# A change to a kernel

A Trainium2 kernel in raw Bass. Each change is traced through the code before it is run; then its result is given, and at the end why.

## The inputs

From the reference program:

~~~python
D_MODEL = 1024
BATCH = 1
SEQ = 256
DEPTH = 1
MOBA_HEADS = 8
MOBA_HEAD_DIM = 64
MOBA_WIDTH = MOBA_HEADS * MOBA_HEAD_DIM
MOBA_BLOCK = 256
MOBA_TOPK = 3
MOBA_QCHUNK = 16
HGRN_HEADS = 4
HGRN_EXPAND = 128
HGRN_HEAD_DIM = 128
HGRN_WIDTH = HGRN_HEADS * HGRN_EXPAND
HGRN_CHUNK = 64
IN_SIZES = (MOBA_WIDTH, MOBA_WIDTH, MOBA_WIDTH,
            HGRN_WIDTH, HGRN_WIDTH, HGRN_WIDTH, HGRN_WIDTH,
            D_MODEL, D_MODEL)
IN_COLS = sum(IN_SIZES)
PEER_HEADS = 8
PEER_NKEYS = 128
PEER_EXPERTS = PEER_NKEYS * PEER_NKEYS
PEER_KEY_DIM = 128
PEER_HALF = PEER_KEY_DIM // 2
PEER_TOPK = 16
PEER_TOKEN_CHUNK = 512
DEEPNORM_ALPHA = (2.0 * DEPTH) ** 0.25
DEEPNORM_BETA = (8.0 * DEPTH) ** -0.25
LN_EPS = 1e-5
RMS_EPS = 1e-6
kernel_name = "hybrid_moba_hgrn2_peer_deepnorm_adaln"
F32 = jnp.float32
_drawn_inputs = setup_inputs
def setup_inputs(seed: int = 0) -> dict:
    key = jax.random.key(seed)
    ks = jax.random.split(key, 20)
    D, L = D_MODEL, DEPTH
    n = jax.random.normal
    return {
        'x': n(ks[0], (BATCH, SEQ, D), F32),
        'c': n(ks[1], (BATCH, D), F32),
        'w_ada': n(ks[2], (L, D, 6 * D), F32) * (0.5 * D ** -0.5),
        'b_ada': n(ks[3], (L, 6 * D), F32) * 0.01,
        'w_in': n(ks[4], (L, D, IN_COLS), F32) * D ** -0.5,
        'w_branch_a': n(ks[5], (L, MOBA_WIDTH, D), F32) * (MOBA_WIDTH ** -0.5 * DEEPNORM_BETA),
        'w_branch_b': n(ks[6], (L, HGRN_WIDTH, D), F32) * (HGRN_WIDTH ** -0.5 * DEEPNORM_BETA),
        'w_out': n(ks[7], (L, D, D), F32) * (D ** -0.5 * DEEPNORM_BETA),
        'hgrn_lb': 1.0 + 0.1 * n(ks[8], (L + 1, HGRN_WIDTH), F32),
        'hgrn_norm_g': 1.0 + 0.01 * n(ks[9], (L, HGRN_WIDTH), F32),
        'ln1_g': 1.0 + 0.01 * n(ks[10], (L, D), F32),
        'ln1_b': 0.01 * n(ks[11], (L, D), F32),
        'peer_wq': n(ks[12], (L, D, PEER_HEADS * PEER_KEY_DIM), F32) * D ** -0.5,
        'peer_subkeys': n(ks[13], (L, PEER_HEADS, 2, PEER_NKEYS, PEER_HALF), F32) * PEER_HALF ** -0.5,
        'peer_u': n(ks[14], (L, PEER_EXPERTS, D), F32) * D ** -0.5,
        'peer_v': n(ks[15], (L, PEER_EXPERTS, D), F32) * DEEPNORM_BETA,
        'ln2_g': 1.0 + 0.01 * n(ks[16], (L, D), F32),
        'ln2_b': 0.01 * n(ks[17], (L, D), F32),
    }
def setup_inputs(seed=0):
    import zlib
    import numpy as np
    out = dict(_drawn_inputs(seed))
    spreads = {}
    factors = {'b_ada': 5.304,
     'hgrn_lb': 23.841,
     'hgrn_norm_g': 200.0,
     'ln1_g': 66.909,
     'ln1_b': 66.349,
     'ln2_g': 194.414,
     'ln2_b': 188.271,
     'w_branch_a': 2.78}
    for name, (base, spread) in spreads.items():
        noise = np.random.default_rng([zlib.crc32(name.encode()), seed]).standard_normal(out[name].shape)
        drawn = base * np.exp(spread * noise) if base else spread * noise
        out[name] = __import__('jax').numpy.asarray(drawn.astype(out[name].dtype))
    for name, factor in factors.items():
        out[name] = (out[name] * factor).astype(out[name].dtype)
    return out
~~~

## The kernel

This version passes the check below. Parts that the changes do not touch are left out, as marked.

~~~python
from contextlib import ExitStack
import concourse.bass as bass
from concourse import mybir
P = 128
F32 = mybir.dt.float32
F32R = mybir.dt.float32r
U32 = mybir.dt.uint32
I32 = mybir.dt.int32
ALU = mybir.AluOpType
ACT = mybir.ActivationFunctionType
AX = mybir.AxisListType.X
T = 256
TT = T // P
D = 1024
KC = D // P
# ... lines 16 to 20 left out
NK = 128
# ... lines 22 to 29 left out
BRANCH, WOUT, WQ, NA = 22, 26, 30, 34
NATURAL = set(range(HI, HI + 2)) | set(range(HGATE, HGATE + 2)) | set(range(VA, VA + 2)) | set(range(WOUT, WQ))
DVE_EVAC = set(range(HQ, HQ + 2)) | set(range(HGATE, HGATE + 2)) | set(range(BRANCH, WQ))
NG = NK // 2
RING = 4
FIRST = 6
FW = 256 * FIRST
UP = 2 * (NA - FIRST)
VP = UP + NK
SCORES_AFTER = (4, 8, 11, 14)
POOL_PIECES = 26
EXP_AFTER = (12, 36)
NORMAL_AT = 74
INDEX_AFTER = 38
# ... lines 44 to 49 stand in the diff
    return sum(1 for p in OH_AT if p // 2 <= g)
ADA_W, ADA_SLOTS = 1024, 4
ADA_TILES = 3 * KC
CHUNK_SLOTS = 3
GT2_ROW, GT2_LOAD, GT2_SUM, GT2_ADD = 60, 70, 72, 112
def ada_tile(t):
    half, k = (t % 2, t // 2) if t < 2 * KC else (2, t - 2 * KC)
    return half // 2, k, half
# ... lines 58 to 65 left out
def ada_at(b):
# ... lines 67 to 73 left out
    assert first >= ADA_TILES
    return out
def layer(nc, xT_d, x_d, c_d, ada1_d, w_ada_d, b_cols_d, b_ada_d, w1_d, ws_d, lb_d, norm_g_d, ln1_g_d, ln1_b_d, ln1_cols_d,
          keys_d, u_d, v_d, ln2_g_d, ln2_b_d, x1_d, gates_d, out_d):
    with ExitStack() as ctx:
        base = nc.sbuf_base + (-nc.sbuf_base) % 64
        def sb(name, at, shape, dt=F32):
            return nc.alloc_sbuf_tensor_at(name, [P] + list(shape), dt, offset=base + 4 * at)
        def sem(name):
            return ctx.enter_context(nc.semaphore(name))
        raw = sb("raw", 0, [RING, 1024])
        w_hi = sb("w_hi", 4096, [RING, 1024], F32R)
# ... lines 86 to 91 stand in the diff
            at = small_at[0]
            small_at[0] += -(-n // 8) * 8
            assert small_at[0] <= AR
            return sb(name, at, [n], dt)
        ident = small("ident", P)
        iota = small("iota", P)
        c_col = small("c_col", KC)
        c_sig = small("c_sig", KC)
# ... lines 100 to 175 left out
        R0 = AR + 32768
        s_cut = sb("s_cut", R0 + 256, [2, NK])
        cand = sb("cand", R0 + 512, [TOPK, TOPK])
        c_cut = sb("c_cut", R0 + 768, [TOPK * TOPK])
        eq = sb("eq", R0 + 1024, [2, TOPK, TOPK])
        top_v = sb("top_v", R0 + 1536, [2, TOPK])
        top_i = sb("top_i", R0 + 1568, [2, TOPK], U32)
        pos = sb("pos", R0 + 1632, [TOPK], U32)
        posf = sb("posf", R0 + 1680, [2, TOPK])
        best = [sb("best0", R0 + 1712, [PH, TOPK]), sb("best1", R0 + 2816, [PH, TOPK])]
        ij = [sb("ij0", R0 + 1840, [2, PH, TOPK]), sb("ij1", R0 + 2560, [2, PH, TOPK])]
        gate = [sb("gate0", AR + 126 * T, [PH, TOPK]), sb("gate1", R0 + 2432, [PH, TOPK])]
        place = sb("place", AR + 127 * T, [PH, TOPK], I32)
        place_f = sb("place_f", R0 + 2096, [PH, TOPK])
        zero = sb("zero", AR + 35328, [ZERO])
        W = sb("W", AR, [NK, T])
        oh_i = [sb(f"oh_i{k}", AR + 32768 + 1024 * k, [4, P]) for k in range(2)]
        oh_j = [sb(f"oh_j{k}", AR + 32768 + 1024 * k + 512, [4, P]) for k in range(2)]
        ws_hi = sb("ws_hi", AR + 32768, [RING, T], F32R)
# ... lines 195 to 200 stand in the diff
        gt2_b = sb("gt2_b", E0 + 2048, [D])
        ln2_g = sb("ln2_g", E0 + 3072, [D])
        ln2_b = sb("ln2_b", E0 + 4096, [D])
        z2 = sb("z2", E0 + 5120, [TT, D])
        ln1_g = sb("ln1_g", E0 + 7168, [D])
        ln1_b = sb("ln1_b", E0 + 8192, [D])
        ada2 = [sb(f"ada2_{s}", AR + 12288 + 1024 * s, [D]) for s in range(2)]
        gt2_acc = [sb(f"gt2_acc{s}", AR + 10240 + 1024 * s, [D]) for s in range(2)]
        def bank(name):
            return ctx.enter_context(nc.psum_tensor(name, [P, 512], F32))
        pw = [bank("pw0"), bank("pw1")]
        pv = [bank("pv0"), bank("pv1")]
        px = [bank("px0"), bank("px1"), bank("px2"), bank("px3")]
        p1 = [pw[1], pv[0], pv[1], px[1], px[2], px[3]]
# ... lines 215 to 220 stand in the diff
        top_b = pv[0][:, P:P + TOPK]
        top_f = pv[0][:, P + TOPK:P + 3 * TOPK].rearrange("p (a k) -> p a k", a=2)
        pos2 = pv[0][:, P + 3 * TOPK:P + 5 * TOPK].bitcast(U32).rearrange("p (a k) -> p a k", a=2)
        raw_landed = [sem(f"raw_landed{s}") for s in range(RING)]
        hi_ready, lo_ready = sem("hi_ready"), sem("lo_ready")
        neg_ready, lo_added = sem("neg_ready"), sem("lo_added")
        piece_used = sem("piece_used")
# ... lines 228 to 267 left out
        xn_ready = [sem(f"xn_ready{t}") for t in range(TT)]
        h2f_act_ready = sem("h2f_act_ready")
        h2_hi_ready, h2_lo_ready = sem("h2_hi_ready"), sem("h2_lo_ready")
        x1_spilled = sem("x1_spilled")
        out_done = sem("out_done")
        score_done, score_used = sem("score_done"), sem("score_used")
        best_ready, gate_exp, gate_ready = sem("best_ready"), sem("gate_exp"), sem("gate_ready")
        zero_ready, zero_landed = sem("zero_ready"), sem("zero_landed")
# ... lines 276 to 281 stand in the diff
        wsplit_hi, wsplit_lo = sem("wsplit_hi"), sem("wsplit_lo")
        end_landed, y_done = sem("end_landed"), sem("y_done")
        x1_back = sem("x1_back")
        var2_ready, std2_ready, rstd_ready, shift_ready, zn_ready, z2_scaled = (sem(s) for s in (
            "var2_ready", "std2_ready", "rstd_ready", "shift_ready", "zn_ready", "z2_scaled"))
        z2_ready = sem("z2_ready")
        block = ctx.enter_context(nc.Block())
        def piece_src(m):
            if m < UP:
                return ws_d[m // 2][:, (m % 2) * 1024:(m % 2 + 1) * 1024]
            src, r = (u_d, m - UP) if m < VP else (v_d, m - VP)
            return src[r // 2][:, (r % 2) * 1024:(r % 2 + 1) * 1024]
        @block.sync
        def _(sp):
# ... lines 296 to 341 left out
            for b in range(FIRST + 2, NA):
# ... lines 343 to 352 left out
                if b == WQ:
                    sp.wait_ge(keys_cleared, 1)
                    for half in range(2):
                        q = slice(half * DH, (half + 1) * DH)
# ... lines 357 to 362 left out
            for m in range(UP, VP + NK):
# ... lines 364 to 372 left out
                if GT2_LOAD <= r < GT2_LOAD + 4 * KC and (r - GT2_LOAD) % 4 == 0:
                    k = (r - GT2_LOAD) // 4
                    if k == 0:
                        sp.wait_ge(piece_used, VP + GT2_ROW)
# ... lines 377 to 379 left out
            for half in range(2):
                q = slice(half * 512, (half + 1) * 512)
# ... lines 382 to 389 left out
        def _(pool):
# ... lines 391 to 403 left out
            nc.gpsimd.affine_select(out=ident[:, :], in_=ident[:, :], compare_op=ALU.not_equal, fill=1.0,
                                    base=0, pattern=[[-1, P]], channel_multiplier=1).then_inc(consts, 1)
            link(nc.gpsimd.iota(dist[:, 0:P].bitcast(I32), pattern=[[-1, P]], base=0, channel_multiplier=1))
            link(nc.gpsimd.iota(dist[:, P:3 * P].bitcast(I32), pattern=[[-1, 2 * P]], base=P, channel_multiplier=1))
            link(nc.gpsimd.tensor_copy(dist[:, :], dist[:, :].bitcast(I32)))
            link(nc.gpsimd.affine_select(out=dist[:, 0:P], in_=dist[:, 0:P], compare_op=ALU.is_ge, fill=FAR,
                                         base=0, pattern=[[-1, P]], channel_multiplier=1))
            nc.gpsimd.affine_select(out=dist[:, P:3 * P], in_=dist[:, P:3 * P], compare_op=ALU.is_ge, fill=FAR,
                                    base=P, pattern=[[-1, 2 * P]], channel_multiplier=1).then_inc(consts, 1)
            link(nc.gpsimd.iota(token[:, :].bitcast(I32), pattern=[[0, 1]], base=0, channel_multiplier=1))
            nc.gpsimd.tensor_copy(token[:, :], token[:, :].bitcast(I32))
            link(nc.gpsimd.iota(iota[:, :].bitcast(I32), pattern=[[1, P]], base=0, channel_multiplier=0))
# ... lines 416 to 429 left out
            nc.gpsimd.affine_select(out=aT[:, :, :, :].rearrange("p a h t -> p (a h) t"),
                                    in_=aT[:, :, :, :].rearrange("p a h t -> p (a h) t"),
                                    compare_op=ALU.is_ge, fill=0.0, base=0,
# ... lines 433 to 439 left out
            pool.dma_start(w_lo[:, ADDED % RING], piece_src(ADDED), accum_op=ALU.add).then_inc(lo_added, 16)
# ... lines 441 to 444 left out
            pool.wait_ge(lo_ready, lo_count(UP - 1))
            for m in range(UP, UP + POOL_PIECES):
# ... lines 447 to 449 left out
            for h in range(PH):
                if h:
                    pool.wait_ge(scattered, 16 * TOPK * h)
                for k in range(TOPK):
                    nc.gpsimd.indirect_dma_start(gates_d, bass.IndirectOffsetOnAxis(ap=place[:, h, k:k + 1], axis=0),
                                                 gate[0][:, h, k:k + 1], None, compute_op=ALU.add).then_inc(scattered, 16)
            pool.wait_ge(piece_used, VP + E_ROWS)
# ... lines 457 to 465 left out
            for half in range(2):
                q = slice(half * 512, (half + 1) * 512)
# ... lines 468 to 470 left out
                nc.gpsimd.tensor_tensor(z2[:, 0, q], z2[:, 0, q], ln2_b[:, q], ALU.add).then_inc(z2_scaled, 1)
            pool.wait_ge(zn_ready, 3)
            nc.gpsimd.tensor_tensor(z2[:, 1, 0:512], z2[:, 1, 0:512], ln2_b[:, 0:512], ALU.add).then_inc(z2_scaled, 1)
        @block.scalar
        def _(act):
            def copy(out, in_, **kw):
                return nc.scalar.activation(out, in_, ACT.Copy, **kw)
            def split_hi(m):
                act.wait_ge(raw_landed[m % RING], 16 * (m // RING + 1))
                if m >= RING:
                    act.wait_ge(piece_used, m - RING + 1)
                if m == ADDED:
                    copy(w_lo[:, m % RING], raw[:, m % RING], scale=-1.0).then_inc(neg_ready, 1)
                copy(w_hi[:, m % RING], raw[:, m % RING]).then_inc(hi_ready, 1)
            def take_query(r):
                act.wait_ge(piece_used, used(WQ + r))
                copy(qpT[:, 2 * r:2 * r + 2], pw[r % 2][:, :].rearrange("p (c t) -> p c t", c=2)).then_inc(act_took, 1)
# ... lines 488 to 493 left out
            def split_hi1(c):
                act.wait_ge(raw1_landed[c % CHUNK_SLOTS], 16 * (c // CHUNK_SLOTS + 1))
                if c == 0:
                    q = slice(0, FW // 2)
                    copy(hi1[0][:, q], raw1[0][:, q]).then_inc(hi1_ready, 1)
                    act.wait_ge(raw1_head_landed, 16)
                    q = slice(FW // 2, FW)
                    copy(hi1[0][:, q], raw1[0][:, q]).then_inc(hi1_ready, 1)
# ... lines 502 to 504 left out
                copy(hi1[c % 2][:, :], raw1[c % CHUNK_SLOTS][:, :]).then_inc(hi1_ready, 1)
# ... lines 506 to 514 left out
            for c in range(KC):
# ... lines 516 to 521 left out
                for out in (a_hi, xT):
# ... lines 523 to 529 left out
            def split_block(b):
                split_hi(2 * (b - FIRST))
                split_hi(2 * (b - FIRST) + 1)
            split_block(FIRST)
            split_block(FIRST + 1)
            for e in range(FIRST):
                src = acc_bank(e)
                act.wait_ge(first_done, e + 1)
                r = e % 2
                if e < HQ:
                    nc.scalar.activation(lf[:, r * 512:(r + 1) * 512], src[:, :], ACT.Sigmoid).then_inc(act_took, 1)
                elif e < HI:
                    nc.scalar.activation(qh[:, r * 512:(r + 1) * 512], src[:, :], ACT.Sigmoid).then_inc(sig_done, 1)
                else:
                    copy(vh[:, :, r * 256:(r + 1) * 256], src[:, :].rearrange("p (a n) -> p a n", a=TT)).then_inc(act_took, 1)
            for b in range(FIRST + 2, NA):
# ... lines 546 to 549 left out
                if e != WOUT + 3:
                    act.wait_ge(piece_used, used(e))
                if VA <= e < VA + 2:
                    r = e - VA
                    copy(va[:, :, r * 256:(r + 1) * 256], pw[s][:, :].rearrange("p (a n) -> p a n", a=TT)).then_inc(act_took, 1)
                if HGATE <= e < HGATE + 2:
                    r = e - HGATE
                    nc.scalar.activation(sgh[:, :, r * 256:(r + 1) * 256], pw[s][:, :].rearrange("p (a n) -> p a n", a=TT),
                                         ACT.Sigmoid).then_inc(sig_done, 1)
                for lo, dst, scale in ((QA, qT, DH ** -0.5), (KA, kT, 1.0)):
                    if lo <= e < lo + 2:
                        r = e - lo
                        copy(dst[:, 2 * r:2 * r + 2], pw[s][:, :].rearrange("p (c t) -> p c t", c=2), scale=scale) \
                            .then_inc(act_took, 1)
                for lo, dst in ((GA, sig_a), (GB, sig_b)):
                    if lo <= e < lo + 4:
                        r = e - lo
                        copy(dst[:, 2 * r:2 * r + 2], pw[s][:, :].rearrange("p (c t) -> p c t", c=2)).then_inc(act_took, 1)
# ... lines 568 to 579 left out
                if b == 14:
                    for t, src in enumerate((px[3], pv[0])):
# ... lines 582 to 584 left out
                        for c in range(2):
                            q = slice(c * CH, (c + 1) * CH)
                            last = copy(aT[q, t, :, c * CH:(c + 1) * CH],
                                        src[q, :].rearrange("p (h t) -> p h t", h=HG)[:, :, c * CH:(c + 1) * CH])
                        last.then_inc(aT_copied, 1)
                if b == 15:
                    for t, src in enumerate((pv[1], px[3])):
                        act.wait_ge(kl_done, t + 1)
                        copy(kl_nat[:, t], src[:, :].rearrange("p (h t) -> p h t", h=HG)).then_inc(kl_ready, 1)
                if b == 19:
                    for t, src in enumerate((px[3], pv[0])):
                        act.wait_ge(o_done, t + 1)
                        copy(o_nat[:, t], src[:, :]).then_inc(o_copied, 1)
                h = b - 13
                if 0 <= h < HEADS:
                    act.wait_ge(s_max, h + 1)
                    x = h % 2
                    for t, q in enumerate((slice(0, P), slice(P, 3 * P))):
# ... lines 603 to 607 left out
                if 0 <= h < HEADS:
# ... lines 609 to 611 left out
                    copy(pT[:, :], px[1][:, 0:3 * P]).then_inc(pT_ready, 1)
# ... lines 613 to 615 left out
                for h in range(1, HEADS, 2):
                    if b == h + 15:
                        act.wait_ge(pv_done, h + 1)
                        copy(yaT[:, h // 2], px[2][:, 0:T]).then_inc(ya_copied, 1)
                if b == 21:
                    for t, src in enumerate((pv[1], px[3])):
                        act.wait_ge(ybT_done, t + 1)
                        last = copy(y_hi[:, 4:8, t * P:(t + 1) * P], src[:, :].rearrange("p (h t) -> p h t", h=HG))
                    last.then_inc(act_hi, 1)
                if b == 22:
                    act.wait_ge(ya_copied, HEADS // 2)
                    copy(y_hi[:, 0:4], yaT[:, :, :]).then_inc(act_hi, 1)
# ... lines 628 to 632 left out
                if BRANCH <= e < BRANCH + 4:
                    r = e - BRANCH
                    act.wait_ge(mix_ready, r + 1)
                    copy(m_hi[:, 2 * r:2 * r + 2], mix[:, :].rearrange("p (c t) -> p c t", c=2)).then_inc(m_hi_ready, 1)
# ... lines 637 to 639 left out
                if e == WOUT + 3:
# ... lines 641 to 648 left out
                    def h2_hi(t, half):
                        q = slice(half * 4, half * 4 + 4)
                        copy(a_hi[:, q, t * P:(t + 1) * P], h2f[:, q, t * P:(t + 1) * P]).then_inc(h2_hi_ready, 1)
                    root(0)
                    act.wait_ge(shift1_ready, 1)
                    for half in range(2):
                        q = slice(half * 512, (half + 1) * 512)
# ... lines 656 to 678 left out
            split_hi(UP)
            split_hi(UP + 1)
            split_hi(UP + 2)
            take_query(3)
            split_hi(UP + 3)
            def split_w(v):
                act.wait_ge(w_gated, v + 1)
                if v >= RING:
                    act.wait_ge(piece_used, VP + v - RING + 1)
                copy(ws_hi[:, v % RING], W[:, v]).then_inc(wsplit_hi, 1)
            def take_upper(n):
                act.wait_ge(oh_used, n + 1)
# ... lines 691 to 696 stand in the diff
                if g == NG - 1:
# ... lines 698 to 723 stand in the diff
            nc.scalar.activation(warm[:, :], ones_col[:, :], ACT.Sqrt)
            for t in range(TT):
                act.wait_ge(var2_ready, t + 1)
                nc.scalar.activation(std[:, t:t + 1], std[:, t:t + 1], ACT.Sqrt).then_inc(std2_ready, 1)
                if t == 0:
                    act.wait_ge(shift_ready, 1)
                    for half in range(2):
                        nc.scalar.activation(z2[:, 0, half * 512:(half + 1) * 512], px[half][:, :], ACT.Identity,
                                             scale=rstd[:, 0:1], bias=shift[:, :]).then_inc(zn_ready, 1)
                else:
                    act.wait_ge(rstd_ready, 1)
                    copy(z2[:, 1, 0:512], px[2][:, :], scale=rstd[:, 1:2]).then_inc(zn_ready, 1)
        @block.tensor
        def _(pe):
# ... lines 738 to 743 left out
            def weights(m):
                return w_hi[:, m % RING], w_lo[:, m % RING]
            def columns_piece(m, out, act_chunk=0, chunks=KC, cols=P, halves=None, x_hi=a_hi, x_lo=a_lo):
                hi, lo = (w.rearrange("p (k c) -> p k c", k=chunks) for w in weights(m))
                if halves is not None:
                    for half in range(2):
                        pe.wait_ge(h2_lo_ready, 2 * half + 2)
                        last = three(out, [(hi[:, k], lo[:, k], a_hi[:, k], a_lo[:, k])
                                           for k in range(half * KC // 2, (half + 1) * KC // 2)], start=half == 0, stop=half == 1)
                    last.then_inc(piece_used, 1)
                    return
                for c in range(cols // P):
                    q = slice(c * P, (c + 1) * P)
                    last = three(out[:, c * T:(c + 1) * T],
                                 [(hi[:, k, q], lo[:, k, q], x_hi[:, act_chunk + k], x_lo[:, act_chunk + k])
                                  for k in range(chunks)])
                last.then_inc(piece_used, 1)
            def rows_piece(b, h, x_hi, x_lo, late=False):
                hi, lo = (w.rearrange("p (k c) -> p k c", k=KC // 2) for w in weights(2 * (b - FIRST) + h))
                for t in range(TT):
                    q = slice(t * P, (t + 1) * P)
                    for ks in (range(2), range(2, 4)):
                        if late and t == 0 and ks[0]:
                            pe.wait_ge(m_lo_ready, 4)
                        last = three(pw[b % 2][:, t * T:(t + 1) * T],
                                     [(x_hi[:, 4 * h + k, q], x_lo[:, 4 * h + k, q], hi[:, k], lo[:, k]) for k in ks],
                                     start=h == 0 and t == 0 and ks[0] == 0, stop=h == 1 and t == 1 and ks[0] == 2)
                last.then_inc(piece_used, 1)
            def rows_block(b, x_hi, x_lo):
                for t, bk in enumerate((pw[b % 2], pv[b % 2])):
                    q = slice(t * P, (t + 1) * P)
                    for h in range(2):
                        hi, lo = (w.rearrange("p (k c) -> p k c", k=KC // 2) for w in weights(2 * (b - FIRST) + h))
                        last = three(bk[:, 0:256], [(x_hi[:, 4 * h + k, q], x_lo[:, 4 * h + k, q], hi[:, k], lo[:, k])
                                                    for k in range(KC // 2)], start=h == 0, stop=h == 1)
                        if t:
                            last.then_inc(piece_used, 1)
# ... lines 781 to 799 left out
            def first_block(b, c):
                hi, lo = (w[c % 2][:, 256 * b:256 * (b + 1)] for w in (hi1, lo1))
                for s in range(2):
                    q = slice(s * P, (s + 1) * P)
                    pair = (a_hi[:, c, q], a_lo[:, c, q], hi, lo) if b in NATURAL else (hi[:, q], lo[:, q], a_hi[:, c], a_lo[:, c])
# ... lines 805 to 821 left out
            def after(b):
                if b == 12:
                    pe.wait_ge(qk_ready, 2)
                    pe.wait_ge(act_took, evac_count(HI + 1))
                    for t, dst in enumerate((px[3], pv[0])):
                        for h in range(HG):
                            q = slice(h * T + t * P, h * T + (t + 1) * P)
                            last = nc.tensor.matmul(dst[:, h * P:(h + 1) * P], k_e[:, q], q_e[:, q], start=True, stop=True)
                        last.then_inc(aT_done, 1)
                if b == 13:
                    for t, dst in enumerate((pv[1], px[3])):
                        if t:
                            pe.wait_ge(aT_copied, 1)
                        for h in range(HG):
                            q = slice(h * T + t * P, h * T + (t + 1) * P)
                            last = nc.tensor.transpose(dst[:, h * P:(h + 1) * P], k_l[:, q], ident[:, :])
                        last.then_inc(kl_done, 1)
                if b in (14, 15):
                    for n in ((0,) if b == 14 else (1, 2)):
                        dst = (pv[0], pv[1], px[3])[n]
# ... lines 842 to 845 left out
                        t, q = n // 2, slice((n % 2) * CH, (n % 2 + 1) * CH)
# ... lines 847 to 850 left out
                if b == 17:
                    pe.wait_ge(aT_ready, 1)
                    pe.wait_ge(state_ready, 3)
                    for t, dst in enumerate((px[3], pv[0])):
                        for h in range(HG):
                            o = slice(h * P, (h + 1) * P)
                            for c in range(2):
                                n, r = 2 * t + c, slice(c * CH, (c + 1) * CH)
# ... lines 859 to 865 left out
                if 0 <= h < HEADS:
# ... lines 867 to 869 left out
                    r = slice((h % 2) * DH, (h % 2 + 1) * DH)
# ... lines 871 to 880 left out
                def values(h):
# ... lines 882 to 885 left out
                    o, v = slice((h % 2) * DH, (h % 2 + 1) * DH), slice(h * DH, (h + 1) * DH)
# ... lines 887 to 892 left out
                if b == 19:
                    pe.wait_ge(yb_ready, 1)
                    for t, dst in enumerate((pv[1], px[3])):
# ... lines 896 to 910 left out
            for b in range(FIRST, NA):
                for h in range(2):
# ... lines 913 to 927 left out
                    if b < BRANCH and b not in NATURAL:
                        columns_piece(m, pw[b % 2][:, h * T:(h + 1) * T])
# ... lines 930 to 932 left out
                    elif b in NATURAL:
                        if b == WOUT:
                            pe.wait_ge(m_lo_ready, 2 + h)
                        x_hi, x_lo = (a_hi, a_lo) if b < BRANCH else (m_hi, m_lo)
                        rows_piece(b, h, x_hi, x_lo, late=b == WOUT and h == 1)
                    elif b < WOUT:
# ... lines 939 to 942 left out
                        columns_piece(m, (pw, pv)[h][b % 2], act_chunk=HG * h, chunks=HG, cols=2 * P,
                                      x_hi=y_hi, x_lo=y_lo)
                    else:
                        if b == WQ and h == 0:
                            transposed_x1()
                        columns_piece(m, pw[b % 2][:, h * T:(h + 1) * T], halves=2 if b == WQ and h == 0 else None)
                after(b)
            def scores(n):
                t, c = divmod(n, PH // 2)
# ... lines 952 to 959 left out
            def u_piece(g, e):
                m = UP + 2 * g + e
                pe.wait_ge(lo_ready, lo_count(m))
                if e == 0:
                    if g < 2:
                        pe.wait_ge(act_took, evac_count(WQ + 2 + g))
                    elif g - 2 < GA_U:
# ... lines 967 to 973 stand in the diff
                    last = nc.tensor.transpose(pv[1][:, a * P:(a + 1) * P], src.rearrange("p h k -> p (h k)"), ident[:, :])
                last.then_inc(idxT_done, 1)
            def one_hots(n):
                pe.wait_ge(oh_ready, n + 1)
                if n >= 4:
                    pe.wait_ge(g_lower_taken, n - 3)
                    pe.wait_ge(g_upper_taken, n - 3)
# ... lines 981 to 987 left out
            for g in range(NG):
                for e in range(2):
                    u_piece(g, e)
                    if 2 * g + e in OH_AT:
                        one_hots(OH_AT.index(2 * g + e))
                if g in SCORES_AFTER:
                    scores(4 + SCORES_AFTER.index(g))
                if g == INDEX_AFTER:
                    transposed()
            def v_part(v, t, halves=(0, 1)):
                m = VP + v
                hi, lo = weights(m)
                q = slice(t * P, (t + 1) * P)
                for x, (l, r) in enumerate(((ws_hi, hi), (ws_hi, lo), (ws_lo, hi))):
# ... lines 1002 to 1010 left out
            for v in range(NK - RING):
# ... lines 1012 to 1014 left out
                last.then_inc(piece_used, 1)
                if v == GT2_ADD:
                    pe.wait_ge(gt2_summed, KC)
                    for half in range(2):
                        for s in range(2):
                            last = nc.tensor.matmul(pw[half][:, :], ones_pp[:, :], gt2_acc[s][:, half * 512:(half + 1) * 512],
# ... lines 1021 to 1033 left out
        def _(dve):
# ... lines 1035 to 1046 left out
            def sum_ada(t):
# ... lines 1048 to 1055 left out
                else:
                    ins = v.scalar_tensor_tensor(a, ada[:, t % ADA_SLOTS], sc_col[:, k:k + 1], a, ALU.mult, ALU.add)
                ins.then_inc(ada_done, 1)
            def split_lo1(c):
                if c == 0:
                    for h in range(2):
                        q = slice(h * FW // 2, (h + 1) * FW // 2)
# ... lines 1063 to 1071 left out
            def sum_part(c, ks):
# ... lines 1073 to 1075 left out
                for k in ks:
                    if c >= 2 and k < 2:
                        continue
# ... lines 1079 to 1083 left out
                    else:
# ... lines 1085 to 1088 left out
                        ins = v.scalar_tensor_tensor(a, ada1[s][:, k], sc_col[:, k:k + 1], a, ALU.mult, ALU.add)
# ... lines 1090 to 1093 left out
                    if k == KC - 1:
                        dve.wait_ge(halves_ready, 2 * c + 2)
                        v.tensor_tensor(part[c % 2][:, 0], part[c % 2][:, 0], part[c % 2][:, 1], ALU.add).then_inc(part_ready, 1)
            def h_lo(c):
                dve.wait_ge(h_hi_ready, c + 1)
                v.tensor_tensor(a_lo[:, c], xT[:, c], a_hi[:, c].bitcast(F32), ALU.subtract).then_inc(h_lo_ready, 1)
# ... lines 1100 to 1106 left out
            link(v.tensor_tensor(lb_max[:, :], lb_e[:, 0:HG], lb_e[:, HG:2 * HG], ALU.add))
            link(v.reciprocal(lb_max[:, :], lb_max[:, :]))
            link(v.tensor_tensor(lb_col[:, :], lb_e[:, 0:HG], lb_max[:, :], ALU.mult))
            v.tensor_scalar(om_lb[:, :], lb_col[:, :], -1.0, 1.0, ALU.mult, ALU.add)
# ... lines 1111 to 1113 left out
            v.tensor_scalar(b_cols[:, :].rearrange("p (k s) -> p k s", s=2)[:, :, 1],
                            b_cols[:, :].rearrange("p (k s) -> p k s", s=2)[:, :, 1], 1.0, None, ALU.add).then_inc(b_cols_ready, 1)
# ... lines 1116 to 1126 left out
            for b in range(FIRST, NA):
                h = b - 13
                if 0 <= h < HEADS:
# ... lines 1130 to 1135 left out
                    link(v.scalar_tensor_tensor(prob[:, x], dist[:, :], -(2.0 ** (-8.0 * (h + 1) / HEADS)), px[0][:, 0:3 * P],
                                                ALU.mult, ALU.add))
# ... lines 1138 to 1142 left out
                if BRANCH <= e < BRANCH + 4:
                    q = slice(2 * (e - BRANCH), 2 * (e - BRANCH) + 2)
                    dve.wait_ge(gates_ready, 1)
                    dve.wait_ge(piece_used, used(e, 0))
                    v.tensor_tensor(br_a[:, :], pw[s][:, :], sig_a[:, q].rearrange("p c t -> p (c t)"), ALU.mult)
# ... lines 1148 to 1151 left out
                if b == FIRST + 1:
                    for r in range(2):
                        q = slice(r * 512, (r + 1) * 512)
                        dve.wait_ge(sig_done, r + 1)
                        v.tensor_tensor(qh[:, q], acc_bank(HQ + r)[:, :], qh[:, q], ALU.mult).then_inc(dve_took, 1)
                if HGATE <= e < HGATE + 2:
# ... lines 1158 to 1160 left out
                    v.tensor_tensor(d, pw[s][:, :].rearrange("p (a n) -> p a n", a=TT), d, ALU.mult).then_inc(dve_took, 1)
                if b == FIRST + 1:
                    dve.wait_ge(act_took, evac_count(HF + 1))
                    dve.wait_ge(first_done, FIRST)
                    for c in range(HG):
                        q = slice(c * T, (c + 1) * T)
                        last = v.tensor_scalar(lf[:, q], lf[:, q], om_lb[:, c:c + 1], lb_col[:, c:c + 1], ALU.mult, ALU.add)
                    link(last)
                    v.tensor_scalar(kh[:, :], lf[:, :], -1.0, 1.0, ALU.mult, ALU.add).then_inc(f_ready, 1)
                if b == 8:
                    dve.wait_ge(lf_ready, 1)
                    dve.wait_ge(consts, 5)
                    link(v.tensor_tensor_scan(bcum[:, :], scan_m[:, :], lf[:, :], 0.0, ALU.mult, ALU.add))
# ... lines 1174 to 1186 left out
                for n in range(NCH - 1):
                    if b == (16, 17, 17)[n]:
                        dve.wait_ge(ds_done, n + 1)
                        src = (pv[0], pv[1], px[3])[n]
                        if n == 0:
                            mark(v.tensor_copy(state[:, 0], src[:, :]), state_ready, 1)
                        else:
# ... lines 1194 to 1196 left out
                            mark(v.tensor_tensor(state[:, n], state[:, n], src[:, :], ALU.add), state_ready, n + 1)
                if b == 19:
# ... lines 1199 to 1203 left out
                    link(v.tensor_reduce(sumsq[:, :], qh[:, :].rearrange("p (g d) -> p g d", d=P), AX, ALU.add))
                    v.tensor_scalar(sumsq[:, :], sumsq[:, :], 1.0 / P, RMS_EPS, ALU.mult, ALU.add).then_inc(ss_ready, 1)
# ... lines 1206 to 1221 left out
                if b == 21:
                    dve.wait_ge(act_hi, 1)
                    for t, src in enumerate((pv[1], px[3])):
                        q = slice(t * P, (t + 1) * P)
                        last = v.tensor_tensor(y_lo[:, 4:8, q], src[:, :].rearrange("p (h t) -> p h t", h=HG),
# ... lines 1227 to 1231 left out
                if BRANCH <= e < BRANCH + 4:
                    r = e - BRANCH
                    q = slice(2 * r, 2 * r + 2)
                    dve.wait_ge(piece_used, used(e))
                    if r >= 1:
                        dve.wait_ge(m_hi_ready, r)
                    ins = v.tensor_tensor(br_b[:, :], pv[s][:, :], sig_b[:, q].rearrange("p c t -> p (c t)"), ALU.mult)
                    mark(ins, dve_took, evac_count(e))
                    mark(v.tensor_tensor(mix[:, :], br_a[:, :], br_b[:, :], ALU.add), mix_ready, r + 1)
# ... lines 1241 to 1249 left out
                if b == WOUT + 1:
                    dve.wait_ge(gt1_done, 1)
                    dve.wait_ge(gt1_bias_landed, 16)
                    v.tensor_tensor(gt1[:, 0:512], px[0][:, :], gt1[:, 0:512], ALU.add)
                    mark(v.tensor_tensor(gt1[:, 512:1024], px[1][:, :], gt1[:, 512:1024], ALU.add), gt1_ready, 1)
                if WOUT <= e < WQ - 1:
                    r = e - WOUT
                    q = slice(r * 256, (r + 1) * 256)
                    dve.wait_ge(piece_used, used(e))
                    if r == 0:
                        dve.wait_ge(x_landed, 32)
                    ins = v.tensor_tensor(x1[:, :, q], pw[s][:, :].rearrange("p (a n) -> p a n", a=TT),
                                          gt1[:, q].unsqueeze(1).broadcast_to([P, TT, 256]), ALU.mult)
                    mark(ins, dve_took, evac_count(e))
                    for t in range(TT):
                        last = v.scalar_tensor_tensor(x1[:, t, q], x_nat[:, t, q], ALPHA, x1[:, t, q], ALU.mult, ALU.add)
# ... lines 1266 to 1268 left out
                    if r == 1:
                        dve.wait_ge(mod2_done, 1)
                        v.tensor_tensor(mod2[:, 0:KC], px[2][:, 0:KC], ln_cols[:, 2 * KC:3 * KC], ALU.add)
                        link(v.scalar_tensor_tensor(mod2[:, KC:2 * KC], px[2][:, KC:2 * KC], 1.0, ln_cols[:, 3 * KC:4 * KC],
                                                    ALU.add, ALU.add))
                        link(v.tensor_tensor(sb_cols[:, :], ln_cols[:, 0:KC], mod2[:, KC:2 * KC], ALU.mult))
                        v.tensor_tensor(mod2[:, 0:KC], mod2[:, 0:KC], sb_cols[:, :], ALU.add)
                        v.tensor_tensor(mod2[:, KC:2 * KC], mod2[:, KC:2 * KC], ln_cols[:, KC:2 * KC], ALU.mult).then_inc(mod2_ln_ready, 1)
                if e == WQ - 1:
                    q = slice(3 * 256, 4 * 256)
                    def tile(t):
                        dve.wait_ge(tile0_done if t == 0 else piece_used, 1 if t == 0 else used(e))
                        ins = v.tensor_tensor(x1[:, t, q], (pw, pv)[t][s][:, 0:256], gt1[:, q], ALU.mult)
# ... lines 1282 to 1285 left out
                        link(v.scalar_tensor_tensor(x1[:, t, q], x_nat[:, t, q], ALPHA, x1[:, t, q], ALU.mult, ALU.add))
                        link(v.bn_stats(bn[:, (4 * t + 3) * 6:(4 * t + 4) * 6], x1[:, t, q]))
                        link(v.bn_aggr(mv[:, 2 * t:2 * t + 2], bn[:, 24 * t:24 * t + 24]))
                        v.tensor_scalar(std[:, t:t + 1], mv[:, 2 * t + 1:2 * t + 2], LN_EPS, None, ALU.add).then_inc(var_ready, 1)
# ... lines 1290 to 1292 left out
                    def h2_lo(t, half):
                        k = slice(half * 4, half * 4 + 4)
                        dve.wait_ge(h2_hi_ready, 2 * half + t + 1)
                        v.tensor_tensor(a_lo[:, k, t * P:(t + 1) * P], h2f[:, k, t * P:(t + 1) * P],
                                        a_hi[:, k, t * P:(t + 1) * P].bitcast(F32), ALU.subtract).then_inc(h2_lo_ready, 1)
# ... lines 1298 to 1305 left out
                    def columns(ks):
                        for k in ks:
                            ins = v.tensor_scalar(h2f[:, k, P:T], x1_columns(1, k),
                                                  mod2[:, KC + k:KC + k + 1], mod2[:, k:k + 1], ALU.mult, ALU.add)
                        ins.then_inc(h2f_ready, 1)
                    normalise(slice(0, 256))
                    normalise(slice(256, 512))
# ... lines 1313 to 1315 left out
                    normalise(slice(512, 1024))
# ... lines 1317 to 1325 left out
            iota16 = pv[0][:, 0:TOPK]
# ... lines 1327 to 1351 left out
            def candidates(i):
# ... lines 1353 to 1358 left out
                at["made"] = go(v.tensor_tensor(cand[:, :, :], top_v[:, 0].unsqueeze(2).broadcast_to([P, TOPK, TOPK]),
                                                top_b.unsqueeze(1).broadcast_to([P, TOPK, TOPK]), ALU.add))
# ... lines 1361 to 1379 left out
            def names(i):
# ... lines 1381 to 1388 left out
                at["last"] = go(v.tensor_reduce(ij[i // PH][:, :, i % PH], eq[:, :, :, :], AX, ALU.add))
            at = {}
            steps = (upper_half, lower_half, candidates, best_eight, next_eight, names)
            def gates(t):
# ... lines 1393 to 1395 left out
                if t == 0:
                    need(go(v.tensor_scalar(place_f[:, :, :], ij[0][:, 0], float(P), token[:, 0:1], ALU.mult, ALU.add)))
                    v.scalar_tensor_tensor(place[:, :, :], ij[0][:, 1], float(P * P), place_f[:, :, :], ALU.mult, ALU.add)
            def normal(t):
                q = slice(t * PH, (t + 1) * PH)
                dve.wait_ge(gate_exp, t + 1)
                need(go(v.tensor_reduce(gsum[:, q], gate[t][:, :, :], AX, ALU.add)))
# ... lines 1403 to 1405 left out
            def one_hots(n):
                k, t = n % 2, P - 4 * n - 4
                if n == 0:
                    dve.wait_ge(idx_ready, 1)
# ... lines 1410 to 1417 left out
            def take_lower(n):
                rows, t = OH_AT[n] // 2 * 2, T - 4 * n - 4
                dve.wait_ge(g_upper_taken, n + 1)
                dve.wait_ge(u_out, OH_AT[n] // 2)
                w = W[:, 0:rows, t:t + 4]
                v.tensor_tensor(w, px[n % 4][:, :].rearrange("p (t j) -> p j t", t=4)[:, 0:rows], w, ALU.mult) \
                    .then_inc(g_lower_taken, 1)
# ... lines 1425 to 1433 stand in the diff
                    step(i)
            gates(0)
            upper_half(PH)
            lower_half(PH)
            dve.wait_ge(lo_ready, lo_count(UP + POOL_PIECES - 1))
            m = UP + POOL_PIECES
            for i in range(PH, TT * PH):
# ... lines 1441 to 1448 left out
            def gate_w(r):
                dve.wait_ge(g_landed[r % RING], 16 * (r // RING + 1))
                dve.wait_ge(u_out, r // 2 + 1)
                v.tensor_tensor(W[:, r, 0:P], W[:, r, 0:P], g_row[:, r % RING], ALU.mult).then_inc(w_gated, 1)
            def split_w(r):
                dve.wait_ge(wsplit_hi, r + 1)
                if r >= RING:
                    dve.wait_ge(piece_used, VP + r - RING + 1)
                v.tensor_tensor(ws_lo[:, r % RING], W[:, r], ws_hi[:, r % RING].bitcast(F32), ALU.subtract).then_inc(wsplit_lo, 1)
            for p in range(m - UP - 3, 2 * NG):
# ... lines 1459 to 1464 stand in the diff
                if p == OH_AT[0] - 3:
                    one_hots(0)
                    one_hots(1)
                if p in OH_AT:
                    n = OH_AT.index(p)
                    take_lower(n)
                    if n + 2 < OH:
                        one_hots(n + 2)
# ... lines 1473 to 1481 stand in the diff
                    gate_w(r + 1)
                split_lo(VP + r)
                split_w(r)
                if GT2_SUM <= r < GT2_SUM + 4 * KC and (r - GT2_SUM) % 4 == 0:
                    k = (r - GT2_SUM) // 4
                    dve.wait_ge(ada2_landed[k % 2], 16 * (k // 2 + 1))
                    a = gt2_acc[k % 2]
                    if k < 2:
                        ins = v.tensor_scalar(a[:, :], ada2[k % 2][:, :], sc_col[:, k:k + 1], None, ALU.mult)
                    else:
                        dve.wait_ge(gt2_summed, k - 1)
                        ins = v.scalar_tensor_tensor(a[:, :], ada2[k % 2][:, :], sc_col[:, k:k + 1], a[:, :], ALU.mult, ALU.add)
                    ins.then_inc(gt2_summed, 1)
                if r == GT2_ADD + 4:
                    dve.wait_ge(gt2_done, 1)
                    dve.wait_ge(gt2_bias_landed, 16)
                    for half in range(2):
                        q = slice(half * 512, (half + 1) * 512)
                        ins = v.tensor_tensor(gt2_b[:, q], pw[half][:, :], gt2_b[:, q], ALU.add)
                    ins.then_inc(gt2_added, 1)
                    dve.wait_ge(gt2_added, 1)
                if r == E_ROWS + 16:
# ... lines 1504 to 1507 left out
                    for t in range(TT):
                        last = v.tensor_tensor(x1_b[:, t], x1_b[:, t], ln1_b[:, :], ALU.add)
                    link(last)
            dve.wait_ge(end_landed, 32)
            def residual(t, half):
                y, q = px[2 * t + half], slice(half * 512, (half + 1) * 512)
                dve.wait_ge(y_done, 2 * t + half + 1)
                link(v.tensor_tensor(y[:, :], y[:, :], gt2_b[:, q], ALU.mult))
                link(v.scalar_tensor_tensor(y[:, :], x1_b[:, t, q], ALPHA, y[:, :], ALU.mult, ALU.add))
                i = (2 * t + half) * 6
                return v.bn_stats(bn[:, i:i + 6], y[:, :])
            def variance(t):
                link(v.bn_aggr(mv[:, 2 * t:2 * t + 2], bn[:, 12 * t:12 * t + 12]))
                v.tensor_scalar(std[:, t:t + 1], mv[:, 2 * t + 1:2 * t + 2], LN_EPS, None, ALU.add).then_inc(var2_ready, 1)
# ... lines 1522 to 1535 left out
            v.scalar_tensor_tensor(z2[:, 1, 512:1024], px[3][:, :], rstd[:, 1:2], ln2_b[:, 512:1024], ALU.mult, ALU.add) \
                .then_inc(z2_ready, 1)
def kernel(**inputs):
# ... lines 1539 to 1550 left out
    qa, ka, va, hq, hf, hi, hg, ga, gb = np.split(w_in, cuts, axis=1)
    br = [a[k][0].reshape(HG, P, 4, 256).transpose(2, 1, 0, 3).reshape(4, P, 1, 1024) for k in ("w_branch_a", "w_branch_b")]
    w1 = np.concatenate([hf, hq, hi], axis=1).reshape(KC, P, FW)
# ... lines 1554 to 1557 left out
    u = a["peer_u"][0].reshape(P, NG, 2, KC, P).transpose(1, 4, 2, 3, 0).reshape(NG, P, 2048)
    v = a["peer_v"][0].reshape(P, NG, 2 * D).transpose(1, 0, 2)
# ... lines 1560 to 1578 left out
~~~

## The check

Each version is built for the chip and then run in the instruction-level simulator with its race detector on. The run must end, and the outputs must be finite and agree with the reference within bounds. A version can fail by a data race, a semaphore race, a deadlock, NaN or inf, wrong values, a read of memory that it has not written, or a refusal by the build. The simulator fills memory that was never written with NaN and refuses most reads of bytes that still belong to an earlier tile.

## Change 1, to the kernel above

~~~diff
--- before.py
+++ after.py
@@ -44,6 +44,7 @@
 OH = P // 4
 OH_AT = [82 + 11 * n // 8 for n in range(OH)]
 GA_U = OH_AT[0] // 2
+WIDE = 40
 ZERO = 256
 ZERO_DMAS = 16
 def taken(g):
@@ -86,6 +87,7 @@
         w_lo = sb("w_lo", 8192, [RING, 1024], F32R)
         a_hi = sb("a_hi", 12288, [KC, T], F32R)
         a_lo = sb("a_lo", 14336, [KC, T], F32R)
+        a_both = sb("a_both", 12288, [2, KC, T], F32R)
         SM, AR = 16384, 17344
         small_at = [SM]
         def small(name, n, dt=F32):
@@ -195,6 +197,7 @@
         ws_lo = sb("ws_lo", AR + 33792, [RING, T], F32R)
         idx = sb("idx", AR + 34816, [3, P])
         g_row = sb("g_row", AR + 34816, [RING, P])
+        u_sum = sb("u_sum", R0 + 2432, [2, T])
         assert base + 4 * (R0 + 2944) <= nc.sbuf_usable_end
         E0, E_ROWS = AR, 36
         x1_b = sb("x1_b", E0, [TT, D])
@@ -215,6 +218,8 @@
         def x1_columns(t, k):
             bank = pv[0] if t == 1 and k in (2, 3) else px[2 * t + k // 4]
             return bank[:, (k % 4) * P:(k % 4 + 1) * P]
+        def u_bank(g, e):
+            return (pw, pv)[e][g % 2]
         def acc_bank(b):
             return p1[b] if b < FIRST else pw[b % 2]
         iota_p = pv[0][:, 0:P]
@@ -276,6 +281,7 @@
         idxT_done, idx_ready = sem("idxT_done"), sem("idx_ready")
         scattered = sem("scattered")
         g_landed = [sem(f"g_landed{s}") for s in range(RING)]
+        u_half_copied, u_summed = sem("u_half_copied"), sem("u_summed")
         u_out, u_gated, w_gated = sem("u_out"), sem("u_gated"), sem("w_gated")
         oh_ready, oh_used, g_lower_taken, g_upper_taken = (sem(s) for s in (
             "oh_ready", "oh_used", "g_lower_taken", "g_upper_taken"))
@@ -691,6 +697,15 @@
                 row, t = OH_AT[n] // 2 * 2, T - 4 * n - 4
                 copy(W[:, row:NK, t:t + 4], px[n % 4][:, :].rearrange("p (t j) -> p j t", t=4)[:, row:NK]) \
                     .then_inc(g_upper_taken, 1)
+            def gelu(p):
+                g, e = divmod(p, 2)
+                act.wait_ge(u_summed, p - 2 * WIDE + 1)
+                left = T - 4 * taken(g)
+                last = nc.scalar.activation(W[:, p, 0:left], u_sum[:, e, 0:left], ACT.Gelu)
+                if left < T:
+                    last = nc.scalar.activation(u_bank(g, e)[:, left:T], u_sum[:, e, left:T], ACT.Gelu)
+                if e:
+                    last.then_inc(u_out, 1)
             for g in range(NG):
                 if g == 8:
                     act.wait_ge(x1_spilled, 16)
@@ -698,26 +713,30 @@
                     act.wait_ge(scattered, 16 * PH * TOPK)
                     for r in range(RING):
                         split_w(r)
+                if g >= WIDE:
+                    for e in range(2):
+                        p = 2 * g + e
+                        act.wait_ge(piece_used, UP + p + 1)
+                        copy(u_sum[:, e], u_bank(g, e)[:, T:2 * T]).then_inc(u_half_copied, 1)
+                        if p > 2 * WIDE:
+                            gelu(p - 1)
+                        split_hi(UP + p + 4)
+                        if p in OH_AT:
+                            take_upper(OH_AT.index(p))
+                    continue
                 split_hi(UP + 2 * g + 4)
                 if g == INDEX_AFTER + 1:
                     act.wait_ge(idxT_done, 1)
                     copy(idx[:, :, :], pv[1][:, 0:3 * P].rearrange("p (a t) -> p a t", a=3)).then_inc(idx_ready, 1)
-                if 2 * g in OH_AT:
-                    take_upper(OH_AT.index(2 * g))
                 act.wait_ge(piece_used, UP + 2 * g + 2)
                 src = pw[g % 2][:, :].rearrange("p (j t) -> p j t", j=2)
-                left = T - 4 * taken(g)
-                last = nc.scalar.activation(W[:, 2 * g:2 * g + 2, 0:left], src[:, :, 0:left], ACT.Gelu)
-                if left < T:
-                    last = nc.scalar.activation(src[:, :, left:T], src[:, :, left:T], ACT.Gelu)
-                last.then_inc(u_out, 1)
+                nc.scalar.activation(W[:, 2 * g:2 * g + 2, :], src, ACT.Gelu).then_inc(u_out, 1)
                 split_hi(UP + 2 * g + 5)
-                if 2 * g + 1 in OH_AT:
-                    take_upper(OH_AT.index(2 * g + 1))
                 for t in range(TT):
                     if g == EXP_AFTER[t]:
                         act.wait_ge(best_ready, t + 1)
                         nc.scalar.activation(gate[t][:, :], gate[t][:, :], ACT.Exp).then_inc(gate_exp, 1)
+            gelu(2 * NG - 1)
             for v in range(NK - RING):
                 split_hi(VP + v + RING)
                 split_w(v + RING)
@@ -967,7 +986,18 @@
                         pe.wait_ge(u_out, g - 1)
                     else:
                         pe.wait_ge(u_gated, g - 1 - GA_U)
-                columns_piece(m, pw[g % 2][:, e * T:(e + 1) * T])
+                if g < WIDE:
+                    columns_piece(m, pw[g % 2][:, e * T:(e + 1) * T])
+                    return
+                if g == WIDE + 1 and e == 0:
+                    pe.wait_ge(idx_ready, 1)
+                bank = u_bank(g, e)
+                hi, lo = (w.rearrange("p (k c) -> p k c", k=KC) for w in weights(m))
+                for k in range(KC):
+                    nc.tensor.matmul(bank[:, :].rearrange("p (a t) -> p a t", a=2), hi[:, k], a_both[:, :, k],
+                                     start=k == 0, stop=False)
+                    last = nc.tensor.matmul(bank[:, 0:T], lo[:, k], a_hi[:, k], start=False, stop=k == KC - 1)
+                last.then_inc(piece_used, 1)
             def transposed():
                 pe.wait_ge(gate_ready, 2)
                 for a, src in enumerate((ij[1][:, 0], ij[1][:, 1], gate[1][:, :, :])):
@@ -1425,9 +1455,15 @@
             def gate_u(g):
                 dve.wait_ge(u_out, g + 1)
                 dve.wait_ge(g_upper_taken, taken(g))
-                w = W[:, 2 * g:2 * g + 2, T - 4 * taken(g):T]
-                v.tensor_tensor(w, pw[g % 2][:, :].rearrange("p (j t) -> p j t", j=2)[:, :, T - 4 * taken(g):T], w, ALU.mult) \
-                    .then_inc(u_gated, 1)
+                q = slice(T - 4 * taken(g), T)
+                for e in range(2):
+                    w = W[:, 2 * g + e, q]
+                    last = v.tensor_tensor(w, u_bank(g, e)[:, q], w, ALU.mult)
+                last.then_inc(u_gated, 1)
+            def add_halves(p):
+                dve.wait_ge(u_half_copied, p - 2 * WIDE + 1)
+                u = u_sum[:, p % 2]
+                v.tensor_tensor(u, u_bank(p // 2, p % 2)[:, 0:T], u, ALU.add).then_inc(u_summed, 1)
             dve.wait_ge(zero_landed, 16 * ZERO_DMAS)
             for i in range(PH):
                 for step in steps:
@@ -1459,6 +1495,10 @@
                 if p == 2 * NG - 1:
                     for r in range(RING):
                         split_w(r)
+                if p > 2 * WIDE:
+                    add_halves(p - 1)
+                if p % 2 and p // 2 - 1 >= GA_U:
+                    gate_u(p // 2 - 1)
                 split_lo(UP + p + 3)
                 if p == NORMAL_AT:
                     normal(1)
@@ -1473,9 +1513,9 @@
                 if p == 2 * NG - 3:
                     for r in range(RING):
                         gate_w(r)
-                if p % 2 and p // 2 >= GA_U:
-                    gate_u(p // 2)
+            add_halves(2 * NG - 1)
             split_lo(VP + 3)
+            gate_u(NG - 1)
             gate_w(RING)
             for r in range(RING, NK):
                 if r + 1 < NK:
~~~

### Trace

1. The diff, in order.
- `WIDE = 40`: from group 40 the u pieces take a new path.
- `a_both`, [2, KC, T] at 12288, aliases `a_hi` and `a_lo`.
- `u_sum`, [2, T] at R0 + 2432, is 512 words in SBUF.
- `u_bank(g, e)` is pw[g % 2] or pv[g % 2].
- New semaphores `u_half_copied` and `u_summed`.
- ACT: a `gelu(p)` helper, a per-piece body for g >= 40, the old body shortened for g < 40, and `gelu(127)` after the loop.
- PE: 512-column matmuls from `a_both`, and an `idx_ready` wait at g = 41.
- DVE: `gate_u` goes per bank and is deferred, and `add_halves(p)` is new.

2. Is the wide matmul arithmetic right? `a_hi` is 8 x 256 = 2048 words, so 12288 + 2048 = 14336 is where `a_lo` starts. `a_both[:, :, k]` is therefore a_hi[k] then a_lo[k], 512 moving columns, one 2 KiB bank. With k = 0, `start` clears the bank and writes all 512 columns. After that, hi·a_hi and lo·a_hi accumulate in columns 0:T, and hi·a_lo in T:2T. The upper half never sees `stop=True`, but the Trainium skill's PSUM page says `last_mm` has no observable effect on hardware. The sum of the halves is the three-product result. The bytes were written as `a_hi` and `a_lo` long before.

3. PSUM reuse. g = 40 uses pw[0] and pv[0]; g = 41 uses pw[1] and pv[1]. pv[1] held the transposed indices. ACT copies them at g = 39 and PE waits `idx_ready` at g = 41, so that closes. pv[0] held `iota_p` and the top-k scratch. The `names` steps come before the p loop on DVE, and piece 80 needs `split_lo` from DVE p = 77. Whether `one_hots` reads `iota_p` stands in left-out lines 1410 to 1417, so nothing is concluded there.

4. Bank turnover. PE at g = 42 waits `u_out` 41, meaning group 40 has passed gelu, and `taken(40)` = 0. PE at g = 43 waits `u_gated` 1, which is `gate_u(41)`. In general group g+2 waits g-40, and `gate_u(g)` is increment g-40. Both match. ACT copies the upper half, then DVE adds after `u_half_copied`, then ACT gelu follows `u_summed`, so one bank is not touched by two engines at once.

5. Could the deferred work deadlock? The middle trip p = 84:
- ACT waits for piece 84, copies, and runs `gelu(83)`, which needs `u_summed` 4.
- That is `add_halves(83)` at the top of DVE p = 84, which needs the copy from ACT p = 83.
- `take_lower` at p = 84 waits for `take_upper` at ACT p = 84. ACT gets there because `add_halves(83)` came first.
- Its `u_out` 42 comes from `gelu(83)`.

At the tail:
- ACT at g = 63 first waits `w_gated` 4, from `gate_w(0..3)` at DVE p = 125.
- DVE p = 125 needs `add_halves(124)` (copy at ACT p = 124), `gate_u(61)` (`u_out` 62 from `gelu(123)`, ACT p = 124) and hi of piece 128 (ACT p = 124).
- PE piece 126 needs `u_gated` 21, which is `gate_u(61)`.
- DVE p = 127 needs `wsplit_hi` 4 and `gelu(125)`, both reachable.
- After the loop, `add_halves(127)` and `split_lo(VP+3)` follow ACT p = 127, and `gate_u(63)` follows `gelu(127)`.

No cycle appears.

6. W regions. `gelu(p)` writes columns 0:left of row p, while `take_upper(n)` writes rows from 2·(OH_AT[n] // 2) on in columns at or above left. `gate_u(g)` now runs at p = 2g+3 and touches rows 2g and 2g+1 in taken columns. A later `take_upper` starts at row 2g+2 or above, and a later `take_lower` uses newer columns. These are disjoint.

7. Reuse of `u_sum` by itself. ACT writes u_sum[e] for p+2 only after `gelu(p)`, which waited for `add_halves(p)`. ACT is strict FIFO by the skill. This closes.

8. Which other names live in the bytes of `u_sum`? It spans R0+2432 to R0+2944. `gate1` is R0+2432..2560, `ij1` R0+2560..2816 and `best1` R0+2816..2944. `transposed()` reads gate and ij before `idxT_done`, and ACT waits for that at g = 39, before its first copy at p = 80. The assert limit is R0+2944, so space is unchanged.

Next, `g_row`: it is at AR + 34816, and R0 = AR + 32768, so it starts at R0+2048. Its size is [RING, P] = 512 words, ending at R0+2560. `idx` has only 384 words, ending at R0+2432. So `g_row[:, 3]` is R0+2432..2560, exactly u_sum[:, 0, 0:128].

9. Are the two lives separate in time? `gate_w(3)` reads `g_row[:, 3]` at DVE p = 125 after `g_landed[3]` reaches 16, so a DMA must fill that slot before then. u_sum[0] is written by the ACT copy at p = 124, read and written by `add_halves(124)` at the top of DVE p = 125, and read by `gelu(124)` at ACT p = 125. It is used again for p = 126.

For safety, the slot-3 load would have to start after `gelu(124)` and land before `gate_w(3)`. Could an existing wait give that? The SP lines are left out, but the diff does not change them, so SP waits on neither new semaphore. Gelu of an even piece increments nothing. The next `u_out`, from `gelu(125)`, comes at ACT p = 126, after `split_w(3)`, which itself needs `gate_w(3)`. That wait would be a cycle.

Another indirect event is `split_hi(UP+129)` at ACT p = 125. A load placed with raw piece VP+3 would wait only for the lo split of piece 127, at DVE p = 124. That leaves the DMA concurrent with the p = 124 copy and add. If the DMA lands before the copy, `gate_w(3)` also multiplies W row 3 by u values.

10. The second use of the slot is row 7. It may be loaded once `gate_w(3)` has run. ACT then writes u_sum[0] for piece 126, DVE adds into it at p = 127, and `gelu(126)` reads it. `w_gated` 4 alone orders the load against none of these. Raw-ring waits might cover this one. The first load has no such help.

11. Weighing. Matmul, banks, counts and progress hold on the printed lines. The fault is the 128-word overlap of `u_sum[:, 0]` with `g_row[:, 3]`, both live around p = 124 to 127. DMA writes and ACT/DVE accesses meet there with no new wait. The race detector should meet that before wrong values reach an output. The exact SP wait is unseen, and so is the use of `iota_p` by the one-hots, which would be a second conflict in pv[0]. The forecast is a data race in SBUF.

Verdict before the run: it fails with a data race (chance of passing: 10 in 100).

### Result

The version read memory that it had not written, or went out of bounds.

~~~text
RuntimeError: Attempt to read data for sbuf tensor a_both_54 (id: 11) accessed memory that's potentially conflicting with
  - a_hi_52 (line 82, 
~~~

## Trying a fix

The message, cut after `(line 82, `, refuses a read through `a_both_54` because its bytes conflict with the separate tensor `a_hi_52`. The change's line `a_both = sb("a_both", 12288, [2, KC, T], F32R)` makes a third allocation over `a_hi` (12288 to 14336) and `a_lo` (14336 to 16384). ACT and DVE write under those two names, then PE at g = 40 reads `a_both[:, :, k]`, which nothing wrote. Step 2 took equal addresses for enough. The repair must give both halves one owner: allocate `a_both` and make the others views, which keeps the wide matmul. The other placement over a live name is that of steps 8 and 9: `u_sum` shares R0+2432 to R0+2560 with `g_row[:, 3]`. Only 384 words stay clear above `g_row`, so one slot of T words at R0+2560 fits if `gelu(p - 1)` precedes the copy of p.

~~~diff
--- before.py
+++ after.py
@@ -86,7 +86,6 @@
         w_hi = sb("w_hi", 4096, [RING, 1024], F32R)
         w_lo = sb("w_lo", 8192, [RING, 1024], F32R)
-        a_hi = sb("a_hi", 12288, [KC, T], F32R)
-        a_lo = sb("a_lo", 14336, [KC, T], F32R)
         a_both = sb("a_both", 12288, [2, KC, T], F32R)
+        a_hi, a_lo = a_both[:, 0], a_both[:, 1]
         SM, AR = 16384, 17344
         small_at = [SM]
@@ -198,5 +197,5 @@
         idx = sb("idx", AR + 34816, [3, P])
         g_row = sb("g_row", AR + 34816, [RING, P])
-        u_sum = sb("u_sum", R0 + 2432, [2, T])
+        u_sum = sb("u_sum", R0 + 2560, [T])
         assert base + 4 * (R0 + 2944) <= nc.sbuf_usable_end
         E0, E_ROWS = AR, 36
@@ -702,7 +701,7 @@
                 act.wait_ge(u_summed, p - 2 * WIDE + 1)
                 left = T - 4 * taken(g)
-                last = nc.scalar.activation(W[:, p, 0:left], u_sum[:, e, 0:left], ACT.Gelu)
+                last = nc.scalar.activation(W[:, p, 0:left], u_sum[:, 0:left], ACT.Gelu)
                 if left < T:
-                    last = nc.scalar.activation(u_bank(g, e)[:, left:T], u_sum[:, e, left:T], ACT.Gelu)
+                    last = nc.scalar.activation(u_bank(g, e)[:, left:T], u_sum[:, left:T], ACT.Gelu)
                 if e:
                     last.then_inc(u_out, 1)
@@ -718,7 +717,7 @@
                         p = 2 * g + e
                         act.wait_ge(piece_used, UP + p + 1)
-                        copy(u_sum[:, e], u_bank(g, e)[:, T:2 * T]).then_inc(u_half_copied, 1)
                         if p > 2 * WIDE:
                             gelu(p - 1)
+                        copy(u_sum[:, :], u_bank(g, e)[:, T:2 * T]).then_inc(u_half_copied, 1)
                         split_hi(UP + p + 4)
                         if p in OH_AT:
@@ -1463,5 +1462,5 @@
             def add_halves(p):
                 dve.wait_ge(u_half_copied, p - 2 * WIDE + 1)
-                u = u_sum[:, p % 2]
+                u = u_sum[:, :]
                 v.tensor_tensor(u, u_bank(p // 2, p % 2)[:, 0:T], u, ALU.add).then_inc(u_summed, 1)
             dve.wait_ge(zero_landed, 16 * ZERO_DMAS)
~~~

One allocation now owns the bytes that ACT and DVE write and PE reads. The left-out uses of `a_hi` and `a_lo` must accept views. `u_sum` ends at R0+2816, inside the asserted limit and clear of `g_row`. `gelu(p - 1)` needs only the add at the top of DVE p, which waits for the copy of p-1, so the new order closes no cycle. The main risk is a second fault: the one-hots likely read `iota_p` in pv[0], which piece 80 overwrites. Chance of passing: 50 in 100.

The patched version failed with a data race.

~~~text
RaceCondition: Single-core race (core 0)
WRITE(u_sum_166) without proper synchronization with prior op READ(u_sum_166) which is Activation instruction #341, but this WRITE is only synchronized with Activation instructions through #339.
Prior Instruction I-2526 : ACT Activation wait:S[u_summed]>=1 out=[dt.float32@W_157_set+20480:[[32768, 128], [1, 256]]] in=[dt.float32@u_sum_166_set:[[256, 128], [1, 256]], 0, 1, 0] func=ActivationFunctionType.Gelu 
Current Instruction I-2527 : ACT Activation out=[dt.float32@u_sum_166_set:[[256, 128], [1, 256]]] in=[dt.float32@pv0_set+256:[[512, 128], [1, 256]], 0, 1, 0] func=ActivationFunctionType.Copy  update:S[u_half_copied]++1
~~~

### A second try, on top of the first

The read refusal is gone, so the views cured it, but the first patch fell short. I-2526 is `gelu(80)`: it reads `u_sum` after `u_summed` reaches 1. I-2527 is the copy of piece 81 into the same `u_sum`, next in ACT's program. The detector counts the gelu as #341, and the copy is ordered only behind #339. ACT's queue order alone does not prove that the gelu's reads are over, and a single slot puts the two side by side. The repair must give each copy a wait on completion of the preceding gelu. An odd piece's gelu already increments `u_out`: g increments precede the copy of piece 2g. An even piece's gelu increments nothing, so it gets `u_even_done`, of which the copy of piece 2g+1 waits for g - WIDE + 1. Two slots would again cover `g_row[:, 3]`.

~~~diff
--- before.py
+++ after.py
@@ -282,4 +282,5 @@
         g_landed = [sem(f"g_landed{s}") for s in range(RING)]
         u_half_copied, u_summed = sem("u_half_copied"), sem("u_summed")
+        u_even_done = sem("u_even_done")
         u_out, u_gated, w_gated = sem("u_out"), sem("u_gated"), sem("w_gated")
         oh_ready, oh_used, g_lower_taken, g_upper_taken = (sem(s) for s in (
@@ -704,6 +705,5 @@
                 if left < T:
                     last = nc.scalar.activation(u_bank(g, e)[:, left:T], u_sum[:, left:T], ACT.Gelu)
-                if e:
-                    last.then_inc(u_out, 1)
+                last.then_inc(u_out if e else u_even_done, 1)
             for g in range(NG):
                 if g == 8:
@@ -719,4 +719,8 @@
                         if p > 2 * WIDE:
                             gelu(p - 1)
+                        if e:
+                            act.wait_ge(u_even_done, g - WIDE + 1)
+                        else:
+                            act.wait_ge(u_out, g)
                         copy(u_sum[:, :], u_bank(g, e)[:, T:2 * T]).then_inc(u_half_copied, 1)
                         split_hi(UP + p + 4)
~~~

Every write of `u_sum` by ACT now follows the last gelu's completion, and both counts come from ACT instructions already issued, so neither wait can hang. At g = 40 the wait for 40 is met by the groups before. Piece 81 filled pv[0] and the first one-hots ran before the stop with no race named, which makes a read of `iota_p` unlikely. Left are one semaphore more and the unseen later trips: the deferred `gate_u` and the tail. Chance of passing: 77 in 100.

The patched version passed the check.

The run confirms the hunks of both tries together; neither the move off `g_row[:, 3]` nor each wait was tested alone, and the patched version was not run on a chip. Together the two patches cure both reported faults. The views leave the addresses that PE reads as they were, so for the first fault they satisfy only the check. The first try gave up the second `u_sum` slot, so each copy waits for the previous gelu. That try also named the wrong piece for pv[0]: by `u_bank`, piece 80 fills pw[0] and piece 81 fills pv[0]. "Two slots would again cover `g_row[:, 3]`" holds only within the printed assert: from R0+2560 they would end at R0+3072, past its R0+2944, and whether SBUF has room for that is not printed. That assert, too, sets the "384 words".

## Why change 1 failed

The rule is the stated check: the simulator refuses most reads of bytes that one tensor owns under another's name. Before the change, PE read both operands under the names that ScalarE and VectorE had written.

The second rule is the race detector's: a ScalarE compute instruction that writes over bytes which an earlier ScalarE compute instruction reads, without reading them itself, needs proof that the read has completed, and queue order is not taken as proof. Before the change there was no `u_sum`; gelu read the bank directly. This race was reported only in the first try's single-slot version; change 1 itself stopped at the refused read.

A chip would not be harmed by the first fault. By the code, the pattern reads exactly the words that hold the two operands, whose last printed writes are ordered before the end of the first WQ piece by `h2_lo_ready`. For that fault only the checker objects; the other hazards are a separate matter.

The trace in hindsight. Step 2 went wrong. It wrote "The bytes were written as `a_hi` and `a_lo` long before" and took physical presence as enough, although step 1 had recorded the alias.

Step 7 also closed too soon with "ACT is strict FIFO". The first try's run shows that the detector does not take queue order as completion, for a gelu and the copy right behind it in one slot. The patched version waits on `u_even_done` or `u_out` there. Whether the detector would have flagged the two-slot form, where the pair stands further apart, was not run.

Steps 8 and 9 counted the overlap with `g_row` slot 3 correctly, and the patched version starts `u_sum` at R0 + 2560, clear of it. Step 8's list left out `zero`, at AR + 35328 = R0 + 2560 with 256 words, exactly the patched slot. VectorE waits on `zero_landed` long before `u_sum` is used, and this reaches ScalarE's first copy through VectorE's later `lo_ready` increments, PE's wait on them and ScalarE's wait on `piece_used`, so that overlap is harmless. No run reported the race that step 11 forecast, and step 11 did not weigh a refusal, which could come as early as piece 80.

Step 3 left the use of `iota_p` by the one-hots open. The patched version passed without touching it.

To carry over. When a change adds a second allocated name over live SBUF bytes and reads through it, check under which name they were written; this simulator refuses most such reads unless they were written under that name or both names are views of one tensor. For a scratch reused on ScalarE, look for a completion wait rather than queue order.
